# A change to a kernel

A Trainium2 kernel in Tile for eight cores. Each change is traced through the code before it is run; then its result is given, and at the end why.

## The inputs

From the reference program:

~~~python
D_MODEL = 2048
BATCH = 1
SEQ = 256
DEPTH = 1
GRID_W = 64
CTX_LEN = 256
SSM_HEADS = 32
SSM_HEAD_DIM = 64
D_SSM = SSM_HEADS * SSM_HEAD_DIM
SSM_GROUPS = 8
D_STATE = 128
CONV_W = 5
CHUNK = 128
D_CONV_CH = D_SSM + 2 * SSM_GROUPS * D_STATE
ATTN_HEADS = 16
KV_HEADS = 4
HEAD_DIM = 128
D_ATTN = ATTN_HEADS * HEAD_DIM
D_KV = KV_HEADS * HEAD_DIM
ROPE_THETA = 10000.0
Q_BLOCK = 128
D_FF = -(-(8 * D_MODEL) // (3 * 256)) * 256
N_MOD = 6
EPS = 1e-6
PROJ_SIZES = (D_SSM, D_CONV_CH, 2 * SSM_HEADS, D_ATTN, D_KV, D_KV, 2 * D_MODEL)
D_IN = sum(PROJ_SIZES)
kernel_name = 'hybrid_ssd_gqa_prefix_dit_block'
_drawn_inputs = setup_float32
def setup_float32(seed: int = 0) -> dict:
    key = jax.random.key(0)
    ks = jax.random.split(key, 24)
    f32 = jnp.float32
    def nrm(k, shape, fan_in, gain=1.0):
        return jax.random.normal(k, shape, f32) * (gain * fan_in ** -0.5)
    dt0 = jnp.exp(jax.random.uniform(ks[9], (DEPTH, 2, SSM_HEADS), f32,
                                     minval=float(np.log(1e-3)), maxval=float(np.log(1e-1))))
    dt_bias = dt0 + jnp.log(-jnp.expm1(-dt0))
    a_log = jnp.log(jax.random.uniform(ks[10], (DEPTH, 2, SSM_HEADS), f32, minval=1.0, maxval=16.0))
    return {
        'x': jax.random.normal(ks[0], (BATCH, SEQ, D_MODEL), f32),
        'c': jax.random.normal(ks[1], (BATCH, D_MODEL), f32),
        'ctx': jax.random.normal(ks[2], (BATCH, CTX_LEN, D_MODEL), f32),
        'c_ctx': jax.random.normal(ks[3], (D_MODEL,), f32),
        'w_mod': nrm(ks[4], (DEPTH, D_MODEL, N_MOD * D_MODEL), D_MODEL, 0.5),
        'b_mod': 0.02 * jax.random.normal(ks[5], (DEPTH, N_MOD * D_MODEL), f32),
        'norm1': 1.0 + 0.05 * jax.random.normal(ks[6], (DEPTH, D_MODEL), f32),
        'w_in': nrm(ks[7], (DEPTH, D_MODEL, D_IN), D_MODEL),
        'conv_w': nrm(ks[8], (DEPTH, CONV_W, D_CONV_CH), CONV_W),
        'conv_b': 0.02 * jax.random.normal(ks[11], (DEPTH, D_CONV_CH), f32),
        'dt_bias': dt_bias,
        'a_log': a_log,
        'd_skip': 1.0 + 0.1 * jax.random.normal(ks[12], (DEPTH, SSM_HEADS), f32),
        'ssm_norm': 1.0 + 0.05 * jax.random.normal(ks[13], (DEPTH, D_SSM), f32),
        'q_norm': 1.0 + 0.05 * jax.random.normal(ks[14], (DEPTH, HEAD_DIM), f32),
        'k_norm': 1.0 + 0.05 * jax.random.normal(ks[15], (DEPTH, HEAD_DIM), f32),
        'w_ssm_br': nrm(ks[16], (DEPTH, D_SSM, D_MODEL), D_SSM),
        'w_attn_br': nrm(ks[17], (DEPTH, D_ATTN, D_MODEL), D_ATTN),
        'w_o': nrm(ks[18], (DEPTH, D_MODEL, D_MODEL), D_MODEL),
        'norm2': 1.0 + 0.05 * jax.random.normal(ks[19], (DEPTH, D_MODEL), f32),
        'w_ffn_in': nrm(ks[20], (DEPTH, D_MODEL, 2 * D_FF), D_MODEL),
        'w_ffn_out': nrm(ks[21], (DEPTH, D_FF, D_MODEL), D_FF),
    }
def setup_float32(seed=0):
    import zlib
    import numpy as np
    out = dict(_drawn_inputs(seed))
    spreads = {}
    factors = {'ctx': 3.717,
     'norm1': 4.533,
     'conv_b': 8.0,
     'd_skip': 8.0,
     'ssm_norm': 6.292,
     'q_norm': 8.0,
     'k_norm': 8.0,
     'norm2': 3.816}
    for name, (base, spread) in spreads.items():
        noise = np.random.default_rng([zlib.crc32(name.encode()), seed]).standard_normal(out[name].shape)
        drawn = base * np.exp(spread * noise) if base else spread * noise
        out[name] = __import__('jax').numpy.asarray(drawn.astype(out[name].dtype))
    for name, factor in factors.items():
        out[name] = (out[name] * factor).astype(out[name].dtype)
    return out
def setup_inputs():
    return {k: jnp.asarray(v).astype(jnp.bfloat16) for k, v in setup_float32(0).items()}
~~~

## The kernel

This version passes the check below. Parts that the changes do not touch are left out, as marked.

~~~python
import contextlib
import ml_dtypes
import numpy as np
import concourse.bass as bass
from concourse import mybir
F32 = mybir.dt.float32
BF = mybir.dt.bfloat16
I32 = mybir.dt.int32
AF = mybir.ActivationFunctionType
ALU = mybir.AluOpType
C8 = ("core_a", "core_b", "hbm")
GROUPS = [list(range(8))]
EPS = 1e-6
KB = 1024
def input_shard_spec():
    return {
        "x": (None, None, C8),
        "ctx": (None, None, C8),
        "norm1": (None, C8),
        "norm2": (None, C8),
        "ssm_norm": (None, C8),
        "dt_bias": (None, None, C8),
# ... lines 23 to 29 left out
def _tables():
    s = np.arange(256)
    inv = np.power(np.float32(10000.0), -np.arange(32, dtype=np.float32) / np.float32(32)).astype(np.float32)
    ang = np.stack([(s // 64).astype(np.float32)[:, None] * inv, (s % 64).astype(np.float32)[:, None] * inv], axis=1)
    cos, sin = np.cos(ang).astype(np.float32), np.sin(ang).astype(np.float32)
    cf = np.stack([cos, cos], axis=2).reshape(256, 128)
    sf = np.stack([-sin, sin], axis=2).reshape(256, 128)
    rope = np.concatenate([cf, sf], axis=1).reshape(2, 128, 256).transpose(1, 0, 2)
    i = np.arange(128)
    u, t = i[:, None], i[None, :]
    tri = np.stack([(u <= t), (u >= t), (u > t), (u < t), np.ones((128, 128)), (u == t)], axis=1).astype(np.float32)
    return np.ascontiguousarray(rope), np.ascontiguousarray(tri).astype(ml_dtypes.bfloat16)
def kernel(tc, ins, outs):
    nc = tc.nc
    out = outs[0]
    V, S, G, T, Q = nc.vector, nc.scalar, nc.gpsimd, nc.tensor, nc.sync
# ... lines 46 to 51 left out
        def __init__(self, dsts):
            self.stack = contextlib.ExitStack()
            self.cc = self.stack.enter_context(tc.collective(replica_groups=GROUPS, shared_outs=dsts, sems=len(dsts)))
            self.n, self.waits = 0, []
        def send(self, dst, src, pattern="R p f -> S p R f"):
            sem = self.cc.sems[self.n]
            self.n += 1
            self.waits.append((sem, self.cc.remote_dma_broadcast_einops(dst, src, remote_sem=sem, repeat=pattern), dst))
        def wait(self):
            for sem, inc, dst in self.waits:
                self.cc.wait_inc(sem, inc, acquire=[dst])
            self.waits = []
        def allgather(self, dst, src, pattern="R p f -> S p R f"):
            self.send(dst, src, pattern)
            self.wait()
        def close(self):
            self.stack.close()
    with tc.sbuf_pool(name="w", bufs=1) as wp, tc.sbuf_pool(name="act", bufs=1) as ap, \
            tc.sbuf_pool(name="tmp", bufs=2) as tp, tc.psum_pool(name="pmm", bufs=4) as pm, \
            tc.psum_pool(name="ptr", bufs=2) as pt, tc.psum_pool(name="psm", bufs=2) as ps:
        def mm():
            return pm.tile([128, 512], F32, tag="mm", name="mmt")
        negh = ap.tile([128, 4], F32, name="negh")
        V.memset(negh[:], -0.5)
        def rsq(o, i, n):
            w = o.shape[-1]
            V.tensor_scalar(o, i, n * EPS, None, op0=ALU.add)
            G.tensor_tensor(o, o, negh[:, 0:w], op=ALU.pow)
        def rsqv(o, i, n, sc):
            nt = tp.tile([128, 4], F32, tag="nt", name="nt")
            x, y, t = nt[:, 0:1], nt[:, 1:2], nt[:, 2:3]
            V.tensor_scalar(x, i, n * EPS, None, op0=ALU.add)
            V.tensor_scalar(y.bitcast(I32), x.bitcast(I32), 1, None, op0=ALU.logical_shift_right)
            V.tensor_scalar(y.bitcast(I32), y.bitcast(I32), -1.0, float(0x5F3759DF), op0=ALU.mult, op1=ALU.add)
            V.tensor_scalar(x, x, -0.5, None, op0=ALU.mult)
            for it_ in range(3):
                V.scalar_tensor_tensor(t, y, x, y, op0=ALU.mult, op1=ALU.mult)
                V.scalar_tensor_tensor(y if it_ < 2 else o, t, 1.5, y, op0=ALU.add, op1=ALU.mult)
            if sc != 1.0:
                V.tensor_scalar(o, o, sc, None, op0=ALU.mult)
        def sig2(o, num, th):
            V.scalar_tensor_tensor(o, th, 1.0, num, op0=ALU.add, op1=ALU.mult)
        def sm():
            return ps.tile([128, 512], F32, tag="sm", name="smt")
        sent = []
        SYNC = mybir.DependencyInfo(mybir.DependencyClass.Sync, mybir.DependencyReason.DATA)
        ET = mybir.EngineType
        def after(ins_, on):
            tc.add_manual_dep(ins_.ins, on.ins.name, SYNC, reason="pace")
        def ld(dst, src, depth=2, on=None):
            ins_ = Q.dma_start(out=dst, in_=src)
            if depth and len(sent) >= depth:
                after(ins_, sent[-depth])
            if on is not None:
                after(ins_, on)
            sent.append(ins_)
        trib = ap.tile([128, 6, 128], BF, name="trib")
        sva = wp.tile([128, 128], BF, offset=129 * KB + 512, name="sva")
        svb = wp.tile([128, 128], BF, offset=129 * KB + 768, name="svb")
        svc = wp.tile([68, 128], BF, offset=130 * KB, name="svc")
        svn = wp.tile([2, 128], BF, offset=136 * KB, name="svn")
        xc = ap.tile([128, 4, 256], BF, name="xc")
        S.dma_start(out=xc[:, 2:4, :], in_=ins["x"][0, :, :].rearrange("(t p) n -> p t n", p=128))
        S.dma_start(out=sva[0:16, :], in_=ins["c"][0, :].rearrange("(k p) -> k p", p=128))
        S.dma_start(out=sva[16:32, :], in_=ins["c_ctx"][:].rearrange("(k p) -> k p", p=128))
        S.dma_start(out=xc[:, 0:2, :], in_=ins["ctx"][0, :, :].rearrange("(t p) n -> p t n", p=128))
        S.dma_start(out=sva[32:128, :], in_=ins["b_mod"][0, :].rearrange("(k p) -> k p", p=128))
        S.dma_start(out=trib[:], in_=tri_d[:])
        S.dma_start(out=svn[:], in_=ins["norm1"][0, :].rearrange("(j p) -> j p", p=128))
        rope = ap.tile([128, 2, 256], F32, name="rope")
        dtb = ap.tile([128, 8], BF, name="dtb")
        alg = ap.tile([128, 8], BF, name="alg")
        dsk = ap.tile([128, 4], BF, name="dsk")
        qkn = ap.tile([128, 2, 128], BF, name="qkn")
        wm1 = wp.tile([128, 16, 2, 256], BF, offset=76 * KB, name="wm1")
        wmod = ins["w_mod"][0, :, :].rearrange("(k p) (i n) -> p k i n", p=128, i=6)
        win = ins["w_in"][0, :, :].rearrange("(k p) n -> p k n", p=128)
        def load_cols(dst, c0, pidexpr, n, nsplit=1, on=None, depth=2):
            st = 16 // nsplit
            for kk in range(nsplit):
                ld(dst[:, kk * st:(kk + 1) * st, :], win[:, kk * st:(kk + 1) * st, bass.ds(pidexpr + c0, n)], on=on, depth=depth)
        wx = wp.tile([128, 16, 512], BF, offset=0, name="wx")
        wdt = wp.tile([128, 16, 64], BF, offset=16 * KB, name="wdt")
        wqkv = wp.tile([128, 16, 512], BF, offset=18 * KB, name="wqkv")
        wz = wp.tile([128, 16, 256], BF, offset=34 * KB, name="wz")
        wm2 = [wp.tile([128, 16, 256], BF, offset=(44 + 8 * i) * KB, name=f"wm2{i}") for i in range(4)]
# ... lines 138 to 152 left out
        idb = trib[:, 5, :]
        tri = ap.tile([128, 6, 128], F32, name="tri")
        idf = tri[:, 5, :]
        onesf = tri[:, 4, :]
        oneb = ap.tile([128, 128], BF, name="oneb")
        anegt = ap.tile([128, 8], F32, name="anegt")
        qks = ap.tile([128, 2, 128], F32, name="qks")
        ssq = ap.tile([128, 4], F32, name="ssq")
        ssg = ap.tile([128, 8, 4], F32, name="ssg")
        rx = ap.tile([128, 4], F32, name="rx")
        rdh = wp.tile([128, 4, 2, 128], BF, offset=125 * KB + 512, name="rdh")
        junk = wp.tile([128, 256], F32, offset=124 * KB + 512, name="junk")
        svx = wp.tile([128, 130], F32, offset=130 * KB + 256, name="svx")
        svy = ap.tile([128, 196], F32, name="svy")
        ssmn = ap.tile([128, 2], F32, name="ssmn")
        cvw = ap.tile([128, 6, 4], F32, name="cvw")
        bmodt = ap.tile([128, 6, 2], F32, name="bmodt")
        bmod = bmodt[:].rearrange("p i j -> p (i j)")
        norm2 = svy[:, 192:194]
        cs = ap.tile([128, 16, 4], BF, name="cs")
        cf = ap.tile([128, 16, 2], F32, name="cf")
        ce = ap.tile([128, 2, 32], F32, name="ce")
        mb = ap.tile([128, 2, 2, 2], F32, name="mb")
        hS = wp.tile([128, 2, 2, 256], BF, offset=127 * KB + 512, name="hS")
        hTj = [wp.tile([128, 8, 256], BF, offset=(108 + 4 * j) * KB + 128, name=f"hTx{j}") for j in range(2)]
        hTc = wp.tile([128, 8, 512], BF, offset=116 * KB + 128, name="hTc")
        xT = ap.tile([128, 2, 2, 128], BF, name="xT")
        manual = contextlib.ExitStack()
        manual.enter_context(tc.manual_schedule(engines={ET.DVE, ET.PE, ET.Activation}))
        if True:
# ... lines 183 to 186 left out
            svp = pt.tile([128, 1024], BF, tag="tr", name="svp")
# ... lines 188 to 202 left out
            def mod1(kh):
                for i in range(2):
                    for j in range(2):
                        o = kh * 16 + (i * 2 + j) * 4
                        for k in range(kh * 4, kh * 4 + 4):
                            T.matmul(mp1[:, o:o + 4], wm1[:, k, i, j * 128:(j + 1) * 128], cs[:, k, :], start=(k % 4 == 0), stop=(k % 4 == 3))
# ... lines 209 to 212 left out
            def scaled_tr(i):
                V.tensor_scalar(rdh[:, i, 0, :], idb, rx[:, i:i + 1], None, op0=ALU.mult)
                V.scalar_tensor_tensor(rdh[:, i, 1, :], idb, rx[:, i:i + 1], rdh[:, i, 0, :], op0=ALU.mult, op1=ALU.subtract)
                for j in range(2):
                    for v in range(2):
                        T.matmul(trj[j][:, i * 128:(i + 1) * 128], xc[:, i, j * 128:(j + 1) * 128], rdh[:, i, v, :], start=(v == 0), stop=(v == 1))
# ... lines 219 to 223 left out
            xTp = pt.tile([128, 1024], BF, tag="tr", name="xTp")
# ... lines 225 to 234 left out
            for n in range(2):
# ... lines 236 to 238 left out
                if n == 0:
                    for j in range(2):
                        ccf.send(hTj[j][:], hS[:, 0, j, :])
                else:
                    ccf.send(hTc[:], hS[:, 1, :, :].rearrange("p j t -> p (j t)"))
            ccf.wait()
            ccf.close()
            S.copy(xT[:].rearrange("p a b c -> p (a b c)"), xTp[:, 0:512])
            V.memset(oneb[:], 1.0)
            V.tensor_copy(tri[:], trib[:])
# ... lines 249 to 252 left out
            svq = pt.tile([128, 1024], BF, tag="tr", name="svq")
            T.transpose(svq[:, 0:128], svb[:], idb)
            T.transpose(svq[:, 128:196], svc[:], idb[0:68, 0:68])
            V.tensor_copy(svy[:], svq[:, 0:196])
            V.tensor_scalar(ssmn[:], svy[:, 194:196], 16.0, None, op0=ALU.mult)
# ... lines 258 to 260 left out
        def hk(k, lo, n):
            if lo < 256:
                return hTc[:, k // 2, (k % 2) * 256 + lo:(k % 2) * 256 + lo + n]
            return hTj[k % 2][:, k // 2, lo - 256:lo - 256 + n]
# ... lines 265 to 268 left out
        wg = wp.tile([128, 16, 512], BF, offset=76 * KB, name="wg")
# ... lines 270 to 275 left out
        wsab = wp.tile([128, 2, 16, 256], BF, offset=92 * KB + 128, name="wsab")
        wsb, wab = wsab[:, 0, :, :], wsab[:, 1, :, :]
        for nm, w in (("w_ssm_br", wsb), ("w_attn_br", wab)):
            for kh in range(2):
                ld(w[:, kh * 8:kh * 8 + 8, :], ins[nm][0, kh * 1024:kh * 1024 + 1024, :].rearrange("(k p) n -> p k n", p=128))
        for i in (3, 0, 1, 2):
            for kh in range(2):
                ld(wm2[i][:, kh * 8:kh * 8 + 8, :], wmod[:, kh * 8:kh * 8 + 8, 2 + i, bass.ds(pid * 256, 256)])
        fm = ap.tile([128, 4, 512], BF, name="fm")
        wds = ap.tile([128, 16, 2, 4], BF, name="wds")
        dt = ap.tile([128, 4, 8], F32, name="dt")
        dta = ap.tile([128, 4, 8], F32, name="dta")
        av = ap.tile([128, 4, 8], F32, name="av")
        avh = ap.tile([128, 2, 2, 8], BF, name="avh")
        dec = ap.tile([128, 80], F32, name="dec")
        dtw = ap.tile([128, 4, 8], F32, name="dtw")
        xtk = ap.tile([128, 4, 256], BF, name="xtk")
        btk = ap.tile([128, 4, 128], BF, name="btk")
        xk = ap.tile([128, 2, 256], BF, name="xk")
        zs = ap.tile([128, 2, 256], BF, name="zs")
        hst = ap.tile([128, 4, 256], BF, name="hst")
        M = ap.tile([128, 4, 512], BF, tag="Mx", bufs=1, name="M")
        vt = ap.tile([128, 4, 128], BF, name="vt")
        qT = ap.tile([128, 2, 4, 128], BF, name="qT")
        kT = ap.tile([128, 2, 512], BF, name="kT")
        yT = ap.tile([128, 2, 2, 128], BF, name="yT")
        oT = ap.tile([128, 512], BF, name="oT")
        mx = ap.tile([128, 4], F32, name="mx")
        sme = ap.tile([128, 4], F32, name="sme")
        sg = ap.tile([128, 4, 256], F32, name="sg")
        m2 = ap.tile([128, 4, 2], F32, name="m2")
        gt1h = ap.tile([128, 2], F32, name="gt1h")
        a2 = ap.tile([128, 2], F32, name="a2")
        gdg = tp.tile([128, 2, 128], F32, tag="t1k", bufs=3, name="gdg")
        triF, triB, sF, sB = (tri[:, n, :] for n in range(4))
        ysa = ap.tile([128, 4], F32, name="ysa")
        ssG = [ap.tile([8, 128], F32, name=f"ssG{i}") for i in range(2)]
        t = {}
        def hb4(a):
            return a.unsqueeze(2).to_broadcast([128, 4, 64])
        def x4(a):
            return a.rearrange("p (h q) -> p h q", h=4)
        def xs_mm(ch, t0, ks=range(16)):
            if (ch, t0) not in t:
                t[ch, t0] = mm()
            for k in ks:
                T.matmul(t[ch, t0][:, 0:256], wx[:, k, ch * 128:(ch + 1) * 128], hk(k, t0, 256), start=(k == 0), stop=(k == 15))
        def conv(ch, t0):
            def cw(w):
                return cvw[:, w, ch:ch + 1]
            u = t[ch, t0][:, 0:256]
            acc = tp.tile([128, 256], F32, tag="cv", bufs=4, name="acc")
            us = wp.tile([128, 256], F32, offset=(129 + (ch * 2 + t0 // 256) % 3) * KB + 512, name=f"us{ch}{t0}")
# ... lines 329 to 335 left out
        def conv2(c):
            ch, t0, acc = c
            ex = tp.tile([128, 256], F32, tag="cv", bufs=4, name="ex")
            S.activation(ex[:], acc[:], AF.Tanh)
            sig2(fm[:, ch, t0:t0 + 256], acc[:], ex[:])
        def dt_mm():
            t["dt"] = sm()
            for i in range(4):
                for k in range(16):
                    T.matmul(t["dt"][:, i * 8:i * 8 + 8], hk(k, i * 128, 128), wds[:, k, :, :].rearrange("p d h -> p (d h)"), start=(k == 0), stop=(k == 15))
        def softplus():
            V.tensor_tensor(dt[:], t["dt"][:, 0:32].rearrange("p (i c) -> p i c", i=4), dtb[:].unsqueeze(1).to_broadcast([128, 4, 8]), op=ALU.add)
            V.tensor_scalar(dta[:], dt[:], -1.0, None, op0=ALU.mult)
            V.tensor_tensor(dta[:], dta[:], dt[:], op=ALU.min)
            S.activation(dta[:], dta[:], AF.Exp)
            S.activation(dta[:], dta[:], AF.Ln, bias=1.0)
        def softplus2():
            V.scalar_tensor_tensor(dt[:], dt[:], 0.0, dta[:], op0=ALU.max, op1=ALU.add)
            V.tensor_tensor(av[:], dt[:], anegt[:].unsqueeze(1).to_broadcast([128, 4, 8]), op=ALU.mult)
            V.tensor_copy(avh[:, 0, :, :], av[:, 2:4, :])
            V.tensor_tensor(avh[:, 1, :, :], av[:, 2:4, :], avh[:, 0, :, :], op=ALU.subtract)
        def decay_mm():
            dcp = t["dc"] = sm()
            def cols(o, n):
                return dcp[:, o:o + n * 8].rearrange("p (i c) -> p i c", c=8)
            T.matmul(cols(0, 4)[:, :, 0:4], sF, av[:, :, 0:4], start=True, stop=True)
            T.matmul(cols(0, 4)[:, :, 4:8], sB, av[:, :, 4:8], start=True, stop=True)
            T.matmul(cols(32, 2)[:, :, 0:4], triF, av[:, 2:4, 0:4], start=True, stop=True)
            T.matmul(cols(32, 2)[:, :, 4:8], triB, av[:, 2:4, 4:8], start=True, stop=True)
            T.matmul(dcp[:, 48:80], onesf, av[:].rearrange("p i c -> p (i c)"), start=True, stop=True)
        def decay_post():
            S.activation(dec[:], t["dc"][:, 0:80], AF.Exp)
            V.tensor_tensor(dtw[:], dec[:, 0:32].rearrange("p (i c) -> p i c", i=4), dt[:], op=ALU.mult)
            V.tensor_tensor(dtw[:, 0, 0:4], dtw[:, 0, 0:4], dec[:, 56:60], op=ALU.mult)
            V.tensor_tensor(dtw[:, 1, 4:8], dtw[:, 1, 4:8], dec[:, 52:56], op=ALU.mult)
        def xb_tr():
            xtp = pt.tile([128, 1024], BF, tag="tr", name="xtp")
            for i in (2, 3, 0, 1):
                for j in range(2):
                    T.transpose(xtp[:, (i * 2 + j) * 128:(i * 2 + j + 1) * 128], fm[:, j, i * 128:(i + 1) * 128], idb)
            V.tensor_copy(xtk[:].rearrange("p a b -> p (a b)"), xtp[:])
            btp = pt.tile([128, 1024], BF, tag="tr", name="btp")
            for i in range(4):
                T.transpose(btp[:, i * 128:(i + 1) * 128], fm[:, 2, i * 128:(i + 1) * 128], idb)
            S.copy(btk[:].rearrange("p a b -> p (a b)"), btp[:, 0:512])
        def xw_pool():
            xw = t["xw"] = wp.tile([128, 6, 256], BF, offset=132 * KB + 512, name="xw")
            for n, (i, d) in enumerate(((0, 0), (1, 0), (0, 1), (1, 1), (2, 0), (3, 1))):
                G.tensor_tensor(x4(xw[:, n, :]), x4(xtk[:, i, :]), hb4(dtw[:, i, d * 4:d * 4 + 4]), op=ALU.mult)
            for it in range(2):
                G.tensor_tensor(x4(xk[:, it, :]), x4(xtk[:, 2 + it, :]), hb4(dsk[:]), op=ALU.mult)
        def xd_dve():
            xd = t["xd"] = wp.tile([128, 4, 256], BF, offset=136 * KB + 512, name="xd")
            for it in range(2):
                for d in range(2):
                    V.tensor_tensor(x4(xd[:, it * 2 + d, :]), x4(xtk[:, 2 + it, :]), hb4(dt[:, 2 + it, d * 4:d * 4 + 4]), op=ALU.mult)
        def g_mm():
            gp = t["gp"] = sm()
            Gm = t["Gm"] = wp.tile([128, 4, 128], BF, offset=138 * KB + 512, name="Gm")
            for it in range(2):
                T.matmul(gp[:, it * 128:(it + 1) * 128], fm[:, 2, 256 + it * 128:384 + it * 128], fm[:, 3, 256 + it * 128:384 + it * 128], start=True, stop=True)
        def g_post():
            gp, Gm = t["gp"], t["Gm"]
            for it in range(2):
                for d in range(2):
                    V.tensor_tensor(Gm[:, it * 2 + d, :], gp[:, it * 128:(it + 1) * 128], tri[:, d, :], op=ALU.mult)
        def seg_rh(n):
            it, d = n // 2, n % 2
            for v in range(2):
                rh = t["rh", n, v] = tp.tile([128, 4, 128], BF, tag=f"rh{v}", bufs=2, name="rh")
                (G if v else V).tensor_tensor(rh[:], trib[:, d, :].unsqueeze(1).to_broadcast([128, 4, 128]),
                                              avh[:, v, it, d * 4:d * 4 + 4].unsqueeze(2).to_broadcast([128, 4, 128]), op=ALU.mult)
        def seg(n):
            ep = mm()
            for v in range(2):
                T.matmul(ep[:], trib[:, 2 + n % 2, :], t["rh", n, v][:].rearrange("p a b -> p (a b)"), start=(v == 0), stop=(v == 1))
            E = t["E", n] = tp.tile([128, 512], BF, tag="E", name="E")
            S.activation(E[:], ep[:], AF.Exp)
        def seg2(n):
            V.tensor_tensor(M[:, n, :].rearrange("p (h t) -> p h t", h=4), t["E", n][:].rearrange("p (h t) -> p h t", h=4),
                            t["Gm"][:, n, :].unsqueeze(1).to_broadcast([128, 4, 128]), op=ALU.mult)
        def z_mm():
            t["z"] = mm()
            for it in range(2):
                for k in range(16):
                    T.matmul(t["z"][:, it * 256:(it + 1) * 256], hk(k, 256 + it * 128, 128), wz[:, k, :], start=(k == 0), stop=(k == 15))
        def z_post():
            ze = tp.tile([128, 512], F32, tag="t2k", bufs=2, name="ze")
            S.activation(ze[:], t["z"][:], AF.Tanh, scale=0.5)
            sig2(zs[:].rearrange("p a b -> p (a b)"), t["z"][:], ze[:])
        qkb = wp.tile([128, 2, 2, 3, 128], BF, offset=124 * KB + 512, name="qkb")
        kcb = wp.tile([128, 2, 2, 128], BF, offset=128 * KB + 512, name="kcb")
        def qkv_mm(i):
            c0 = 0 if i >= 2 else 256
            pq = t["pq", i] = mm()
            for k in range(16):
                T.matmul(pq[:, c0:512], hk(k, i * 128, 128), wqkv[:, k, c0:512], start=(k == 0), stop=(k == 15))
        def qkv_sq(i):
            pq = t["pq", i]
            hs = 0 if i >= 2 else 2
            qv = pq[:, 0:384].rearrange("p (h d) -> p h d", h=3)
            sq3 = tp.tile([128, 3], F32, tag="sq3", name="sq3")
            rq = t["rq", i] = tp.tile([128, 3], F32, tag="rq", name="rq")
            jk = wp.tile([128, 128], BF, offset=127 * KB + 512, name=f"jk{i}")
            for h in range(hs, 3):
                S.activation(jk[:], qv[:, h, :], AF.Square, accum_out=sq3[:, h:h + 1])
            S.copy(vt[:, i, :], pq[:, 384:512])
            G.tensor_scalar(rq[:, hs:3], sq3[:, hs:3], 128 * EPS, None, op0=ALU.add)
            G.tensor_tensor(rq[:, hs:3], rq[:, hs:3], negh[:, hs:3], op=ALU.pow)
        def kc_post(i):
            pq, rq = t["pq", i], t["rq", i]
            kf = tp.tile([128, 128], F32, tag="ssr", name="kf")
            V.scalar_tensor_tensor(kf[:], pq[:, 256:384], rq[:, 2:3], qks[:, 1, :], op0=ALU.mult, op1=ALU.mult)
            G.tensor_copy(kcb[:, 0, i, :], kf[:])
            G.tensor_tensor(kcb[:, 1, i, :], kf[:], kcb[:, 0, i, :], op=ALU.subtract)
        def qk_post_a(i):
            pq, rq, it = t["pq", i], t["rq", i], i - 2
            qv = pq[:, 0:384].rearrange("p (h d) -> p h d", h=3)
            tq = tp.tile([128, 3, 128], F32, tag="t15", bufs=3, name="tq")
            for h in range(3):
                V.scalar_tensor_tensor(tq[:, h, :], qv[:, h, :], rq[:, h:h + 1], qks[:, h // 2, :], op0=ALU.mult, op1=ALU.mult)
            t1 = t["t1", i] = wp.tile([128, 3, 128], F32, offset=(129 + i - 2) * KB + 512 * (i - 1), name=f"t1{i}")
            t2 = t["t2", i] = tp.tile([128, 3, 128], F32, tag="t15", bufs=3, name="t2")
            V.tensor_tensor(t1[:], tq[:], rope[:, it, 0:128].unsqueeze(1).to_broadcast([128, 3, 128]), op=ALU.mult)
            def half(a, x):
                return a.rearrange("p h (a f c) -> p h a f c", a=2, f=2)[:, :, :, x, :]
# ... lines 462 to 465 left out
        def qk_post_b(i):
            t1, t2, it = t["t1", i], t["t2", i], i - 2
            V.tensor_tensor(t1[:], t1[:], t2[:], op=ALU.add)
            S.copy(qkb[:, 0, it, :, :], t1[:])
        def qk_post_c(i):
            t1, it = t["t1", i], i - 2
            V.tensor_tensor(qkb[:, 1, it, :, :], t1[:], qkb[:, 0, it, :, :], op=ALU.subtract)
        def qk_tr(v):
            qkp = pt.tile([128, 1024], BF, tag="tr", name="qkp")
            for it in range(2):
                T.transpose(qkp[:, it * 128:(it + 1) * 128], kcb[:, v, it, :], idb)
            for it in range(2):
                T.transpose(qkp[:, (2 + it) * 128:(3 + it) * 128], qkb[:, v, it, 2, :], idb)
            for it in range(2):
                for h in range(2):
                    o = 4 + h * 2 + it
                    T.transpose(qkp[:, o * 128:(o + 1) * 128], qkb[:, v, it, h, :], idb)
            (S.copy if v == 0 else V.tensor_copy)(kT[:, v, :], qkp[:, 0:512])
            S.copy(qT[:, v, :, :].rearrange("p a b -> p (a b)"), qkp[:, 512:1024])
        def state_mm():
            xw = t["xw"]
            h0p = t["h0"] = mm()
            for d in range(2):
                for i in range(2):
                    T.matmul(h0p[:, d * 256:(d + 1) * 256], btk[:, i, :], xw[:, d * 2 + i, :], start=(i == 0), stop=(i == 1))
            sxp = t["sx"] = mm()
            T.matmul(sxp[:, 0:256], btk[:, 2, :], xw[:, 4, :], start=True, stop=True)
            T.matmul(sxp[:, 256:512], btk[:, 3, :], xw[:, 5, :], start=True, stop=True)
        def state_post():
            h0p, sxp = t["h0"], t["sx"]
            S.copy(hst[:, 0:2, :].rearrange("p a b -> p (a b)"), h0p[:])
            htm = tp.tile([128, 2, 256], F32, tag="t2k", bufs=2, name="htm")
            V.tensor_tensor(x4(htm[:, 0, :]), x4(h0p[:, 256:512]), hb4(dec[:, 76:80]), op=ALU.mult)
            V.tensor_tensor(hst[:, 2, :], htm[:, 0, :], sxp[:, 256:512], op=ALU.add)
            V.tensor_tensor(x4(htm[:, 1, :]), x4(h0p[:, 0:256]), hb4(dec[:, 64:68]), op=ALU.mult)
            V.tensor_tensor(hst[:, 3, :], htm[:, 1, :], sxp[:, 0:256], op=ALU.add)
        def y_mm(it):
            xd = t["xd"]
            yp = t["yp", it] = mm()
            for h in range(4):
                o = slice(h * 64, h * 64 + 64)
                for d in range(2):
                    T.matmul(yp[:, o], M[:, it * 2 + d, h * 128:(h + 1) * 128], xd[:, it * 2 + d, o], start=(d == 0), stop=False)
                T.matmul(yp[:, o], idb, xk[:, it, o], start=False, stop=True)
            yo = t["yo", it] = mm()
            CT = fm[:, 3, 256 + it * 128:384 + it * 128]
            T.matmul(yo[:, 0:256], CT, hst[:, 0 if it == 0 else 3, :], start=True, stop=True)
            T.matmul(yo[:, 256:512], CT, hst[:, 2 if it == 0 else 1, :], start=True, stop=True)
        def y_post(it):
            yp, yo = t["yp", it], t["yo", it]
            ya = t["ya", it] = tp.tile([128, 2, 256], F32, tag="t2k", bufs=2, name="ya")
            for d in range(2):
                V.tensor_tensor(x4(ya[:, d, :]), x4(yo[:, d * 256:(d + 1) * 256]), hb4(dec[:, 32 + it * 8 + d * 4:36 + it * 8 + d * 4]), op=ALU.mult)
            V.tensor_tensor(ya[:, 0, :], ya[:, 0, :], ya[:, 1, :], op=ALU.add)
            V.tensor_tensor(ya[:, 0, :], ya[:, 0, :], yp[:, 0:256], op=ALU.add)
            (V if it else G).tensor_tensor(ya[:, 0, :], ya[:, 0, :], zs[:, it, :], op=ALU.mult)
            S.activation(ya[:, 1, :], ya[:, 0, :], AF.Square, accum_out=ysa[:, it:it + 1])
        yGs = []
        def y_norm():
            rsq(ysa[:, 2:4], ysa[:, 0:2], 1024)
        def y_norm_b():
            for it in range(2):
                yb = t["yb", it] = tp.tile([128, 256], BF, tag="t5", bufs=4, name="yb")
                V.tensor_scalar(yb[:], t["ya", it][:, 0, :], ysa[:, 2 + it:3 + it], None, op0=ALU.mult)
        def y_out():
            ytp = pt.tile([128, 1024], BF, tag="tr", name="ytp")
            for it in range(2):
                for j in range(2):
                    o = (it * 2 + j) * 128
                    T.transpose(ytp[:, o:o + 128], t["yb", it][:, j * 128:(j + 1) * 128], idb)
            yv = ytp[:, 0:512].rearrange("p (i j t) -> p i j t", i=2, j=2)
            V.tensor_scalar(yT[:, :, 0, :], yv[:, :, 0, :], ssmn[:, 0:1], None, op0=ALU.mult)
            S.activation(yT[:, :, 1, :], yv[:, :, 1, :], AF.Copy, scale=ssmn[:, 1:2])
            for it in range(2):
                t["cc"].send(yGs[it][:], yT[:, it, :, :].rearrange("p j t -> p (j t)"))
            t["cc"].wait()
        def open_mid():
            yGs.extend(wp.tile([128, 8, 256], BF, offset=(132 + 4 * it) * KB + 512, name=f"yG{it}") for it in range(2))
            t["oG"] = wp.tile([128, 8, 512], BF, offset=108 * KB + 128, name="oG")
            t["mGa"] = wp.tile([128, 2, 8, 256], BF, offset=116 * KB + 128, name="mGa")
            t["xaGa"] = wp.tile([128, 2, 8, 258], BF, offset=84 * KB, name="xaGa")
            dsts = [yGs[0][:], yGs[1][:], t["oG"][:], t["mGa"][:, 0, :, :], t["mGa"][:, 1, :, :]]
            for th in range(2):
                dsts += [t["xaGa"][:, th, :, :], ssG[th][:]]
            t["cc"] = Gathers(dsts)
        def score(g):
            if "PP" not in t:
                t["PP"] = wp.tile([128, 8, 512], BF, offset=124 * KB + 512, name="PP")
            P = t["PP"][:, 0:4, :]
            sp = mm()
            for n, (a, b) in enumerate(((0, 0), (0, 1), (1, 0))):
                T.matmul(sp[:], qT[:, a, g, :], kT[:, b, :], start=(n == 0), stop=(n == 2))
            V.tensor_reduce(mx[:, g:g + 1], sp[:], axis=mybir.AxisListType.X, op=ALU.max, negate=True)
            S.activation(P[:, g, :], sp[:], AF.Exp, bias=mx[:, g:g + 1], accum_out=sme[:, g:g + 1])
        def soft_diag(g):
            if "dg" not in t:
                t["dg"] = tp.tile([128, 4, 128], BF, tag="rh1", bufs=2, name="dg")
            V.reciprocal(sme[:, g:g + 1], sme[:, g:g + 1])
            V.tensor_scalar(t["dg"][:, g, :], idb, sme[:, g:g + 1], None, op0=ALU.mult)
        def pt_mm(g):
            P, PT, dg = t["PP"][:, 0:4, :], t["PP"][:, 4:8, :], t["dg"]
            pp = mm()
            for kt in range(4):
                T.matmul(pp[:, kt * 128:(kt + 1) * 128], P[:, g, kt * 128:(kt + 1) * 128], dg[:, g, :], start=True, stop=True)
            S.copy(PT[:, :, g * 128:(g + 1) * 128], pp[:].rearrange("p (k q) -> p k q", k=4))
        def pv():
            PT = t["PP"][:, 4:8, :]
            ao = mm()
            for kt in range(4):
                T.matmul(ao[:], vt[:, kt, :], PT[:, kt, :], start=(kt == 0), stop=(kt == 3))
            t["oTc"] = S.copy(oT[:], ao[:])
            t["cc"].allgather(t["oG"][:], oT[:])
        def gate(n):
            gq = t["gq", n] = mm() if n < 2 else sm()
            for k in range(16):
                T.matmul(gq[:, 0:256], wg[:, k, n * 128:(n + 1) * 128], hk(k, 256, 256), start=(k == 0), stop=(k == 15))
        def gate_post(n):
            S.activation(sg[:, n, :], t["gq", n][:, 0:256], AF.Tanh, scale=0.5)
        def mod2_steps():
            t["mp2"] = sm()
            for i in (3, 0, 1, 2):
                for j in range(2):
                    o = i * 2 + j
                    for k in range(16):
                        T.matmul(t["mp2"][:, o * 2:o * 2 + 2], wm2[i][:, k, j * 128:(j + 1) * 128], cs[:, k, 0:4:2], start=(k == 0), stop=(k == 15))
                        yield
        def mod2_post():
            mp2 = t["mp2"]
            m2f = m2[:].rearrange("p a b -> p (a b)")
            V.tensor_tensor(m2f, mp2[:, 0:16:2], bmod[:, 4:12], op=ALU.add)
            V.tensor_tensor(m2f, mp2[:, 1:16:2], m2f, op=ALU.add)
            V.tensor_scalar(gt1h[:], m2[:, 0, :], 0.5, None, op0=ALU.mult)
            V.scalar_tensor_tensor(a2[:], m2[:, 2, :], 1.0, norm2, op0=ALU.add, op1=ALU.mult)
            for j in range(2):
                V.tensor_scalar(gdg[:, j, :], idf, m2[:, 3, j:j + 1], 0.5, op0=ALU.mult, op1=ALU.mult)
        def gt2_bcast():
            gt2b = t["gt2b"] = wp.tile([128, 256], F32, offset=130 * KB + 512, name="gt2b")
            gbp = sm()
            T.matmul(gbp[:, 0:256], onesf, gdg[:].rearrange("p j n -> p (j n)"), start=True, stop=True)
            S.copy(gt2b[:], gbp[:, 0:256])
        if True:
            ev, od = range(0, 16, 2), range(1, 16, 2)
# ... lines 608 to 624 left out
            softplus()
            gate(0)
            xb_tr()
            softplus2()
            gate(1)
            g_mm()
            decay_mm()
# ... lines 632 to 635 left out
            g_post()
            gate_post(0)
            gate_post(1)
            qkv_mm(2)
            seg(0)
# ... lines 641 to 654 left out
            qk_post_b(2)
            qk_post_c(2)
            qkv_mm(0)
            qkv_sq(3)
# ... lines 659 to 665 left out
            state_post()
            gate(2)
            qk_post_b(3)
            y_mm(0)
            y_post(0)
            y_mm(1)
            qk_post_c(3)
            gate(3)
            gate_post(2)
            y_post(1)
            qk_tr(0)
            qk_tr(1)
            score(0)
            y_norm()
            open_mid()
            score(1)
            soft_diag(0)
            score(2)
            y_norm_b()
            soft_diag(1)
            score(3)
            gate_post(3)
            y_out()
            pt_mm(0)
            pt_mm(1)
            soft_diag(2)
            pt_mm(2)
            soft_diag(3)
            pt_mm(3)
            pv()
        wf = wp.tile([128, 16, 1408], BF, offset=0, name="wf")
        wfi = ins["w_ffn_in"][0, :, :].rearrange("(k p) n -> p k n", p=128)
        wo = wp.tile([128, 16, 256], BF, offset=76 * KB, name="wo")
        def ld_wf(c0, c1, u, d0, nk, on=None):
            for k in range(0, 16, nk):
                ld(wf[:, k:k + nk, d0:d0 + c1 - c0], wfi[:, k:k + nk, bass.ds(pid * 704 + (u * 5632 + c0), c1 - c0)], on=on)
# ... lines 702 to 706 left out
        w1 = wp.tile([128, 8, 5, 256], BF, offset=44 * KB, name="w1")
        w2 = wp.tile([64, 8, 256], BF, offset=64 * KB, name="w2")
        wfo = ins["w_ffn_out"][0, :, :].rearrange("(r f) n -> r f n", r=8)
        def load_w1(on):
            for r in range(8):
                ld(w1[:, r, :, :], wfo[r, 0:640, :].rearrange("(i p) n -> p i n", p=128), on=on)
            ld(w2[:], wfo[:, 640:704, :].rearrange("r p n -> p r n"))
        mGa, xaGa = t["mGa"], t["xaGa"]
        hids = [wp.tile([128, 6, 128], BF, offset=124 * KB + 512 + 1536 * i, name=f"hid{i}") for i in range(2)]
        xmk = [wp.tile([128, 256], F32, offset=(127 + i) * KB + 512, name=f"xmk{i}") for i in range(2)]
        rbs = [wp.tile([128, 128], F32, offset=129 * KB + 512 + 512 * i, name=f"rb{i}") for i in range(2)]
        xmm = ap.tile([128, 4, 256], F32, tag="Mx", bufs=1, name="xmm")
        xms = [xmm[:, i, :].rearrange("p (j t) -> p j t", j=2) for i in range(2)]
        fGa = wp.tile([128, 8, 256], BF, offset=132 * KB + 512, name="fGa")
        fGb = [wp.tile([128, 8, 128], BF, offset=(136 + 2 * i) * KB + 512, name=f"fGb{i}") for i in range(2)]
        xas = [ap.tile([128, 2, 129], BF, name=f"xa{i}") for i in range(2)]
        def branch(th, n):
            w = wsb if n < 2 else wab
            j = n % 2
            if ("bp", th) not in t:
                t["bp", th] = mm()
            if n >= 2:
                oGv = t["oG"][:].rearrange("p r (h i t) -> p r h i t", h=2, i=2)
            for k in range(16):
                rhs = yGs[th][:, k // 2, (k % 2) * 128:(k % 2) * 128 + 128] if n < 2 else oGv[:, k // 2, k % 2, th, :]
                next(m2s, None)
                next(m2s, None)
                T.matmul(t["bp", th][:, n * 128:(n + 1) * 128], w[:, k, j * 128:(j + 1) * 128], rhs, start=(k == 0), stop=(k == 15))
        def merge(th):
            mt = tp.tile([128, 4, 128], F32, tag="t2k", bufs=2, name="mt")
            sig2(mt[:], t["bp", th][:].rearrange("p (n t) -> p n t", n=4), sg[:, :, th * 128:(th + 1) * 128])
            mb2 = tp.tile([128, 2, 128], BF, tag="t5", bufs=4, name="mb2")
            V.tensor_tensor(mb2[:], mt[:, 0:2, :], mt[:, 2:4, :], op=ALU.add)
            t["cc"].allgather(mGa[:, th, :, :], mb2[:].rearrange("p j t -> p (j t)"))
        def wo_mm(th):
            t["op", th] = mm()
            for j in range(2):
                for k in range(16):
                    T.matmul(t["op", th][:, j * 128:(j + 1) * 128], wo[:, k, j * 128:(j + 1) * 128], mGa[:, th, k // 2, (k % 2) * 128:(k % 2) * 128 + 128], start=(k == 0), stop=(k == 15))
        def mid_post(th):
            xm, xa = xms[th], xas[th]
            sqb = t["sqb", th] = tp.tile([128, 2, 128], BF, tag="t5", bufs=4, name="sqb")
            for j in range(2):
                V.scalar_tensor_tensor(xm[:, j, :], t["op", th][:, j * 128:(j + 1) * 128], gt1h[:, j:j + 1], xT[:, j, th, :], op0=ALU.mult, op1=ALU.add)
                V.tensor_scalar(xa[:, j, 0:128], xm[:, j, :], a2[:, j:j + 1], None, op0=ALU.mult)
                V.tensor_copy(xa[:, j, 128:129], m2[:, 1, j:j + 1])
            S.activation(sqb[:], xm, AF.Square)
        def sums(th):
            sqb = t["sqb", th]
            sp2 = sm()
            for j in range(2):
                T.matmul(sp2[:, 0:128], oneb[:], sqb[:, j, :], start=(j == 0), stop=(j == 1))
            ssr = tp.tile([1, 128], F32, tag="ssr", name="ssr")
# ... lines 760 to 762 left out
            t["cc"].wait()
            xkp = sm()
            for j in range(2):
                T.transpose(xkp[:, j * 128:(j + 1) * 128], xms[th][:, j, :], idf)
            S.copy(xmk[th][:], xkp[:, 0:256])
        def norm(th):
            rp = sm()
            T.matmul(rp[:, 256:257], ssG[th][:], tri[0:8, 4, 0:1], start=True, stop=True)
            rs = tp.tile([128, 2], F32, tag="ys", name="rs")
            V.tensor_copy(rs[:, 0:1], rp[:, 256:257])
            rsqv(rs[:, 1:2], rs[:, 0:1], 2048, 1.0)
            rdg = t["rdg", th] = tp.tile([128, 128], F32, tag="ssr", name="rdg")
            V.tensor_scalar(rdg[:], idf, rs[:, 1:2], 2048 ** 0.5, op0=ALU.mult, op1=ALU.mult)
        def norm2b(th):
            rp = sm()
            T.matmul(rp[:, 0:128], onesf, t["rdg", th][:], start=True, stop=True)
            V.tensor_copy(rbs[th][:], rp[:, 0:128])
        def ffn_mm(th, i):
            fp = t["fp", th, i] = mm()
            for u in range(1 if i == 5 else 2):
                for k in range(16):
                    w0 = u * 768 + i * 128
                    last = T.matmul(fp[:, u * 256:u * 256 + 129], wf[:, k, w0:w0 + 128], xaGa[:, th, k // 2, (k % 2) * 129:(k % 2) * 129 + 129], start=(k == 0), stop=(k == 15))
            return last
        def ffn_post(th, i):
            hid, rb, n = hids[th], rbs[th], (1 if i == 5 else 2)
            fv = t["fp", th, i][:].rearrange("p (u t) -> p u t", u=2)
            bs = tp.tile([128, 3], F32, tag="bs", name="bs")
            tgu = tp.tile([128, 2, 128], F32, tag="t1k", bufs=3, name="tgu")
            sl = tp.tile([128, 128], F32, tag="t5", bufs=4, name="sl")
            V.tensor_tensor(tgu[:, 0:n, :], fv[:, 0:n, 0:128], rb[:].unsqueeze(1).to_broadcast([128, n, 128]), op=ALU.mult)
            V.tensor_copy(bs[:, 0:n], fv[:, 0:n, 128:129].rearrange("p u t -> p (u t)"))
            V.tensor_scalar(bs[:, 2:3], fv[:, 0, 128:129], 0.5, None, op0=ALU.mult)
            pe = 128 if i < 5 else 64
            if i < 5:
                S.activation(tgu[:, 1, :], tgu[:, 1, :], AF.Identity, bias=bs[:, 1:2])
            else:
                S.activation(tgu[0:64, 1, :], tgu[64:128, 0, :], AF.Identity, bias=bs[64:128, 0:1])
            S.activation(sl[0:pe, :], tgu[0:pe, 0, :], AF.Tanh, bias=bs[0:pe, 2:3], scale=0.5)
            V.scalar_tensor_tensor(tgu[0:pe, 0, :], tgu[0:pe, 0, :], bs[0:pe, 0:1], tgu[0:pe, 1, :], op0=ALU.add, op1=ALU.mult)
            sig2(hid[0:pe, i, :], tgu[0:pe, 0, :], sl[0:pe, :])
        def hid_ag(th):
            ccb.send(hG1[th][:], hids[th][:, 0:5, :].rearrange("p i t -> p (i t)"))
            ccb.send(hG2[th][:], hids[th][0:64, 5, :])
            ccb.wait()
        def out_mm(th, lo, hi, fG):
            fo = mm()
            for r in range(8):
                for i in range(5):
                    T.matmul(fo[:, lo:hi], hG1[th][:, r, i * 128:(i + 1) * 128], w1[:, r, i, lo:hi], start=(r == 0 and i == 0), stop=False)
            for r in range(8):
                T.matmul(fo[:, lo:hi], hG2[th][:, r, :], w2[:, r, lo:hi], start=False, stop=(r == 7))
            ft = tp.tile([128, 256], F32, tag="t1k", bufs=3, name="ft")
            V.tensor_tensor(ft[:, lo:hi], fo[:, lo:hi], t["gt2b"][:, lo:hi], op=ALU.mult)
            fb = tp.tile([128, 256], BF, tag="t5", bufs=4, name="fb")
            V.tensor_tensor(fb[:, lo:hi], ft[:, lo:hi], xmk[th][:, lo:hi], op=ALU.add)
            ccb.allgather(fG[:], fb[:, lo:hi])
        if True:
            m2s = mod2_steps()
            ld_wf(256, 640, 1, 1024, 4, t["oTc"])
            ld_wf(640, 704, 1, 704, 16)
            branch(0, 0)
            branch(0, 1)
            branch(1, 0)
            branch(1, 1)
            mod2_post()
            branch(0, 2)
            branch(0, 3)
            merge(0)
# ... lines 832 to 840 left out
            hG1 = [wp.tile([128, 8, 640], BF, offset=(92 + 10 * i) * KB + 128, name=f"hG1{i}") for i in range(2)]
            hG2 = [wp.tile([64, 8, 128], BF, offset=(112 + 2 * i) * KB + 128, name=f"hG2{i}") for i in range(2)]
# ... lines 843 to 880 left out
~~~

## The check

Each version is built for the chip and then run in the instruction-level simulator with its race detector on. The run must end, and the outputs must be finite and agree with the reference within bounds. A version can fail by a data race, a semaphore race, a deadlock, NaN or inf, wrong values, a read of memory that it has not written, or a refusal by the build. The simulator fills memory that was never written with NaN and refuses most reads of bytes that still belong to an earlier tile. Tile gives a tile its slot at its first write; tiles of one tag take their slots in the order in which the code first writes them, while other ready work may be reordered; a deadlock over slots is found when the kernel is built. The race detector takes semaphore waits and drains, with what follows from them, as order. Queue order serves between TensorE's matmuls and transposes, except in the row-tile case below; on another engine it does not order a compute instruction's write after an earlier compute instruction's read, whatever the distance. It also counts as data races, when nothing orders them, two engines on one PSUM bank and 32-partition quadrant, reads included; two matmuls from different row tiles of one tiling mode into one bank and quadrant; and two Pool instructions in which different Q7 cores both read or both write the same 16 partitions, the cores being counted from each operand's start partition. A wait on an engine's compute instruction covers its earlier compute instructions. Most reads of SBUF or PSUM bytes last written under another tensor's name are refused, padding included.

## Change 1, to the kernel above

~~~diff
--- before.py
+++ after.py
@@ -71,8 +71,9 @@
             tc.psum_pool(name="ptr", bufs=2) as pt, tc.psum_pool(name="psm", bufs=2) as ps:
         def mm():
             return pm.tile([128, 512], F32, tag="mm", name="mmt")
-        negh = ap.tile([128, 4], F32, name="negh")
-        V.memset(negh[:], -0.5)
+        negh = ap.tile([128, 5], F32, name="negh")
+        V.memset(negh[:, 0:4], -0.5)
+        V.memset(negh[:, 4:5], -1.0)
         def rsq(o, i, n):
             w = o.shape[-1]
             V.tensor_scalar(o, i, n * EPS, None, op0=ALU.add)
@@ -278,7 +279,7 @@
         for nm, w in (("w_ssm_br", wsb), ("w_attn_br", wab)):
             for kh in range(2):
                 ld(w[:, kh * 8:kh * 8 + 8, :], ins[nm][0, kh * 1024:kh * 1024 + 1024, :].rearrange("(k p) n -> p k n", p=128))
-        for i in (3, 0, 1, 2):
+        for i in range(4):
             for kh in range(2):
                 ld(wm2[i][:, kh * 8:kh * 8 + 8, :], wmod[:, kh * 8:kh * 8 + 8, 2 + i, bass.ds(pid * 256, 256)])
         fm = ap.tile([128, 4, 512], BF, name="fm")
@@ -512,10 +513,12 @@
             T.matmul(yo[:, 0:256], CT, hst[:, 0 if it == 0 else 3, :], start=True, stop=True)
             T.matmul(yo[:, 256:512], CT, hst[:, 2 if it == 0 else 1, :], start=True, stop=True)
         def y_post(it):
-            yp, yo = t["yp", it], t["yo", it]
+            yo = t["yo", it]
             ya = t["ya", it] = tp.tile([128, 2, 256], F32, tag="t2k", bufs=2, name="ya")
             for d in range(2):
                 V.tensor_tensor(x4(ya[:, d, :]), x4(yo[:, d * 256:(d + 1) * 256]), hb4(dec[:, 32 + it * 8 + d * 4:36 + it * 8 + d * 4]), op=ALU.mult)
+        def y_post_b(it):
+            ya, yp = t["ya", it], t["yp", it]
             V.tensor_tensor(ya[:, 0, :], ya[:, 0, :], ya[:, 1, :], op=ALU.add)
             V.tensor_tensor(ya[:, 0, :], ya[:, 0, :], yp[:, 0:256], op=ALU.add)
             (V if it else G).tensor_tensor(ya[:, 0, :], ya[:, 0, :], zs[:, it, :], op=ALU.mult)
@@ -560,14 +563,17 @@
         def soft_diag(g):
             if "dg" not in t:
                 t["dg"] = tp.tile([128, 4, 128], BF, tag="rh1", bufs=2, name="dg")
-            V.reciprocal(sme[:, g:g + 1], sme[:, g:g + 1])
-            V.tensor_scalar(t["dg"][:, g, :], idb, sme[:, g:g + 1], None, op0=ALU.mult)
+            if g < 3:
+                G.tensor_tensor(sme[:, g:g + 1], sme[:, g:g + 1], negh[:, 4:5], op=ALU.pow)
+            else:
+                V.reciprocal(sme[:, g:g + 1], sme[:, g:g + 1])
+            (G if g < 3 else V).tensor_scalar(t["dg"][:, g, :], idb, sme[:, g:g + 1], None, op0=ALU.mult)
         def pt_mm(g):
             P, PT, dg = t["PP"][:, 0:4, :], t["PP"][:, 4:8, :], t["dg"]
             pp = mm()
             for kt in range(4):
                 T.matmul(pp[:, kt * 128:(kt + 1) * 128], P[:, g, kt * 128:(kt + 1) * 128], dg[:, g, :], start=True, stop=True)
-            S.copy(PT[:, :, g * 128:(g + 1) * 128], pp[:].rearrange("p (k q) -> p k q", k=4))
+            (S.copy if g % 2 else V.tensor_copy)(PT[:, :, g * 128:(g + 1) * 128], pp[:].rearrange("p (k q) -> p k q", k=4))
         def pv():
             PT = t["PP"][:, 4:8, :]
             ao = mm()
@@ -575,20 +581,26 @@
                 T.matmul(ao[:], vt[:, kt, :], PT[:, kt, :], start=(kt == 0), stop=(kt == 3))
             t["oTc"] = S.copy(oT[:], ao[:])
             t["cc"].allgather(t["oG"][:], oT[:])
-        def gate(n):
-            gq = t["gq", n] = mm() if n < 2 else sm()
-            for k in range(16):
+        def gate(n, ks=range(16)):
+            if ("gq", n) not in t:
+                t["gq", n] = mm() if n < 2 else sm()
+            gq = t["gq", n]
+            for k in ks:
                 T.matmul(gq[:, 0:256], wg[:, k, n * 128:(n + 1) * 128], hk(k, 256, 256), start=(k == 0), stop=(k == 15))
         def gate_post(n):
             S.activation(sg[:, n, :], t["gq", n][:, 0:256], AF.Tanh, scale=0.5)
         def mod2_steps():
             t["mp2"] = sm()
-            for i in (3, 0, 1, 2):
+            for i in (0, 1, 2, 3):
                 for j in range(2):
                     o = i * 2 + j
                     for k in range(16):
                         T.matmul(t["mp2"][:, o * 2:o * 2 + 2], wm2[i][:, k, j * 128:(j + 1) * 128], cs[:, k, 0:4:2], start=(k == 0), stop=(k == 15))
                         yield
+        m2s = mod2_steps()
+        def mods(n):
+            for _ in range(n):
+                next(m2s, None)
         def mod2_post():
             mp2 = t["mp2"]
             m2f = m2[:].rearrange("p a b -> p (a b)")
@@ -668,31 +680,42 @@
             qk_post_b(3)
             y_mm(0)
             y_post(0)
+            qk_post_c(3)
+            y_post_b(0)
             y_mm(1)
-            qk_post_c(3)
-            gate(3)
+            qk_tr(0)
+            gate(3, range(8))
+            y_post(1)
+            y_post_b(1)
+            qk_tr(1)
+            gate(3, range(8, 16))
             gate_post(2)
-            y_post(1)
-            qk_tr(0)
-            qk_tr(1)
             score(0)
+            mods(16)
             y_norm()
             open_mid()
             score(1)
+            mods(16)
             soft_diag(0)
             score(2)
+            mods(16)
+            soft_diag(1)
             y_norm_b()
-            soft_diag(1)
             score(3)
-            gate_post(3)
+            mods(16)
             y_out()
             pt_mm(0)
             pt_mm(1)
             soft_diag(2)
+            mods(8)
             pt_mm(2)
+            mods(24)
             soft_diag(3)
             pt_mm(3)
+            gate_post(3)
+            mods(32)
             pv()
+            mod2_post()
         wf = wp.tile([128, 16, 1408], BF, offset=0, name="wf")
         wfi = ins["w_ffn_in"][0, :, :].rearrange("(k p) n -> p k n", p=128)
         wo = wp.tile([128, 16, 256], BF, offset=76 * KB, name="wo")
@@ -729,8 +752,6 @@
                 oGv = t["oG"][:].rearrange("p r (h i t) -> p r h i t", h=2, i=2)
             for k in range(16):
                 rhs = yGs[th][:, k // 2, (k % 2) * 128:(k % 2) * 128 + 128] if n < 2 else oGv[:, k // 2, k % 2, th, :]
-                next(m2s, None)
-                next(m2s, None)
                 T.matmul(t["bp", th][:, n * 128:(n + 1) * 128], w[:, k, j * 128:(j + 1) * 128], rhs, start=(k == 0), stop=(k == 15))
         def merge(th):
             mt = tp.tile([128, 4, 128], F32, tag="t2k", bufs=2, name="mt")
@@ -818,14 +839,12 @@
             V.tensor_tensor(fb[:, lo:hi], ft[:, lo:hi], xmk[th][:, lo:hi], op=ALU.add)
             ccb.allgather(fG[:], fb[:, lo:hi])
         if True:
-            m2s = mod2_steps()
             ld_wf(256, 640, 1, 1024, 4, t["oTc"])
             ld_wf(640, 704, 1, 704, 16)
             branch(0, 0)
             branch(0, 1)
             branch(1, 0)
             branch(1, 1)
-            mod2_post()
             branch(0, 2)
             branch(0, 3)
             merge(0)
~~~

### Trace

1. The hunks in order.
 - `negh` goes from [128,4] to [128,5] F32; column 4 is set to -1.0.
 - The `wm2` loads run in the order 0..3.
 - `y_post` splits into `y_post` and `y_post_b`; `ya` keeps tag t2k.
 - `soft_diag(0..2)` moves to Pool (`sme`, `dg` in tag rh1).
 - `pt_mm(0)` and `pt_mm(2)` evacuate with VectorE into `PT`.
 - `gate` takes a range of k; `gate(3)` is split in halves.
 - `mod2_steps` runs in order 0..3, driven by `mods(n)`; `mp2` is in PSUM tag sm.
 - The schedule is reordered and `mod2_post` follows `pv`.
 - The `next(m2s, None)` calls, the old `m2s` and the old `mod2_post` call go.

2. `negh`. A row grows from 16 to 20 bytes, both inside one 32-byte allocation unit. Are all columns written? `negh[:, 0:4]` gets -0.5 and `negh[:, 4:5]` gets -1.0. `rsq` reads `negh[:, 0:w]` with w = 2 in the printed call; `qkv_sq` reads `negh[:, hs:3]`. Both stay in columns 0..3, so the old readers still get -0.5.

3. `wm2` order. Tile i still takes `wmod` index 2 + i at offset (44+8i) KB, so only the arrival order moves. Matmul `o = i * 2 + j` still writes columns 2o and 2o+1, the layout `mod2_post` reads with `mp2[:, 0:16:2]` and `[:, 1:16:2]`. Could PE now wait on a load that needs later work? The loads are issued in code before `fm`, and the printed `after` edges point only to earlier sends. Their bytes, 44 to 76 KB, lie above `wz` (34 to 42 KB) and below `wg` at 76 KB. Lines 270 to 275 are left out, but the passing `gate(0)` already consumes `wg`. No edge to later PE work is visible.

4. Count of modulation matmuls. The generator yields after each matmul, so n calls issue n of them: 16+16+16+16+8+24+32 = 128, equal to 4·2·16. The first call writes columns 0:2 with `start=True`; call 65 is i=2, j=0, k=0; call 128 is i=3, j=1, k=15 with `stop=True`. `mod2_post` comes after the last. Nothing is short.

5. Does pausing in mid group lose a sum? `mods(8)` stops in a group at k=7, and `pt_mm(2)` follows. The Trainium skill's PSUM page states that a `first_mm` matmul clears bits over its whole 2 KiB bank in the quadrants written. `mp2` is [128,512] F32, a bank of its own, and `pp` comes from another pool and bank. Inside `mp2` groups run one after another. `gate(3)` likewise pauses at k=7 while `qk_tr(1)` transposes into a ptr bank; its second half has k=8..15, `start` false. The sums survive.

6. Slots of tag sm, bufs 2. The visible sequence is `gp`, `dc`, gate(2), gate(3), `mp2`. The first `mods(16)` needs the slot of gate(2), whose only reader `gate_post(2)` now stands before `score(0)`, and gate(3)'s matmuls stand before it. gate(3) keeps the other slot until `gate_post(3)`. Does any `sm()` fall between `mp2` and `mod2_post`? Scores, `pt_mm` and `pv` call `mm()`; `y_out` uses `pt`. None does, so no cycle arises there.

7. Slots of tag mm, bufs 4. `y_mm(0)` and `y_mm(1)` take four tiles; `y_post(0)` and `y_post_b(0)` stand before `y_mm(1)`, so `yp`, `yo` of it=0 have their readers in front. `score(0)` can reuse the slot of `yp` 0. The tiles before, `h0` and `sx`, are read by `state_post` earlier. Later `pp` tiles are each evacuated before four more are needed. The manual order on DVE, PE and Activation has no backward need.

8. Tag t2k, bufs 2: `ya` 0 and `ya` 1 are first written in the same order as before, after `htm`, and read last in `y_norm_b`; `mt` comes later. In `y_post_b(0)`, the first read of `ya[:, 1, :]` follows both products of `y_post(0)`. The DVE work between them, `qk_post_c(3)`, touches `t1` and `qkb` only.

9. `qk_tr` moved up. `qk_tr(0)` reads `qkb[:, 0, ...]`, written by `qk_post_b(2)` and `(3)`, both earlier; `qk_tr(1)` reads `qkb[:, 1, ...]` from `qk_post_c(2)` and `(3)`, now both before it. Of tag tr only `xtp`, `btp` precede and both are copied out. In `qk_tr(1)` VectorE and ScalarE read one bank; Tile's bank tracking serializes two engines there.

10. Pool `soft_diag`. Operands are SBUF: `sme`, `negh`, `idb`, `dg`; none is PSUM, which Pool cannot reach. `sme` is an Exp sum whose maximum term is 1, so it lies between about 1 and 512, and `pow` with -1 is its finite reciprocal. Both Pool instructions start at partition 0, so each core works on its own 16 partitions; the read of `sme` after the in-place `pow` is a dependency Tile tracks. ScalarE's `accum_out` for g+1 is another column. `dg` column 3 comes from VectorE, disjoint bytes. The first `dg` write is g=0 on Pool, after the rh1 tiles, whose readers are the `seg` matmuls. Can Pool be stuck behind `t["cc"].wait()` in `y_out` before `soft_diag(2)`? The sends it waits on read `yT`, which needs nothing from `soft_diag(2)`.

11. VectorE evacuation into `PT`. One PSUM source, bf16 SBUF output, shape [128,4,128] on both sides. `PP` at 124.5 to 132.5 KB covers old `qkb`, `kcb` and `t1`. Does VectorE's first `PT` write wait for their readers? `PP` is first written by `score(0)`, and `pp` depends through PE on those Exp results, so the order follows. g=0..3 fill separate column ranges, and `pv` reads after all.

12. `wg` and `xaGa`. `xaGa` at 84 KB covers the upper half of `wg`. Both halves of `gate(3)` stand before `open_mid`, and the `hk` reads of hT bytes under `oG` do too. `gate_post(3)` reads only PSUM and writes `sg`, needed by `merge`, later.

13. `mod2_post` after `pv`. It reads `bmod` and `norm2`, written early, and writes `m2`, `gt1h`, `a2`, `gdg`. `gdg` remains first of the printed t1k tiles. The old position was also ahead of `merge(0)`. `branch` without its `next` calls still issues all 16 matmuls per n.

14. No fault was found. The riskiest new access is `mp2` taking gate(2)'s bank in mid attention; it is closed by `gate_post(2)` placed before the first `mods(16)`, with the total of 128 calls completing before `mod2_post`. The forecast is that the version runs through with the same values up to rounding.

Verdict before the run: it passes the check (chance of passing: 88 in 100).

### Result

The version passed the check.

## Why change 1 passed

A near version was refused by the build:

~~~text
AssertionError: tensor_scalar on nc.gpsimd: op0=divide and op1=bypass must each be one of bypass, add, subtract, mult, max, min, is_equal, is_gt, is_ge, is_le, is_lt, the Pool engine's TENSOR_SCALAR op set (neuron-cc: NCC_IXCG966 "Instruction engine check failed (Pool)"; a bit-vector op pair is a Vector-engine-only form there, NCC_IBIR766). not_equal and the bit-vector ops run on nc.vector.tensor_scalar; divide, pow, mod and abs_max on neither engine's tensor_scalar
~~~

From that version to this one:

~~~diff
--- before.py
+++ after.py
@@ -72,6 +72,7 @@
         def mm():
             return pm.tile([128, 512], F32, tag="mm", name="mmt")
-        negh = ap.tile([128, 4], F32, name="negh")
-        V.memset(negh[:], -0.5)
+        negh = ap.tile([128, 5], F32, name="negh")
+        V.memset(negh[:, 0:4], -0.5)
+        V.memset(negh[:, 4:5], -1.0)
         def rsq(o, i, n):
             w = o.shape[-1]
@@ -563,5 +564,9 @@
             if "dg" not in t:
                 t["dg"] = tp.tile([128, 4, 128], BF, tag="rh1", bufs=2, name="dg")
-            (V if g == 3 else G).tensor_scalar(t["dg"][:, g, :], idb, sme[:, g:g + 1], None, op0=ALU.divide)
+            if g < 3:
+                G.tensor_tensor(sme[:, g:g + 1], sme[:, g:g + 1], negh[:, 4:5], op=ALU.pow)
+            else:
+                V.reciprocal(sme[:, g:g + 1], sme[:, g:g + 1])
+            (G if g < 3 else V).tensor_scalar(t["dg"][:, g, :], idb, sme[:, g:g + 1], None, op0=ALU.mult)
         def pt_mm(g):
             P, PT, dg = t["PP"][:, 0:4, :], t["PP"][:, 4:8, :], t["dg"]
~~~

The softmax normalisation for g = 0 to 2 moves from VectorE to Pool, and the place where that most easily breaks is the operation chosen there. The near version formed the diagonal in one Pool instruction, `tensor_scalar(..., op0=ALU.divide)`. The build refused it: by the message, Pool's `tensor_scalar` takes neither `divide` nor `pow`, and VectorE's takes neither as well, so g = 3 would have been no better.

This version forms the reciprocal first, with `G.tensor_tensor(sme[:, g:g + 1], sme[:, g:g + 1], negh[:, 4:5], op=ALU.pow)`. That is a different instruction, one that `rsq` and `qkv_sq` already issue on Pool with `negh`. The exponent comes from `V.memset(negh[:, 4:5], -1.0)`, while columns 0 to 3 keep -0.5 for the old readers. The diagonal then needs only `op0=ALU.mult`, which is in the message's list.

The rest holds by count. The `mods` calls sum to 128, the generator's 4·2·16 matmuls, before `mod2_post`. `mp2` takes a bank of tag `sm` after `gate_post(2)` has been placed ahead of the first `mods(16)`, and no other `sm()` is called until `mod2_post`.

On a chip. No chip run of this version is shown, and a pass in the simulator leaves that open.

The trace in hindsight. The forecast was right. Step 10 decided it, though it tested memory, value range and core mapping and left the question of whether Pool takes the two operations unasked; the message and the `pow` lines of `rsq` and `qkv_sq` answer it. Its statement that the readers of the rh1 tiles are the `seg` matmuls agrees with the printed code. Its closing question rests on a wrong premise: `t["cc"].wait()` only declares the counts that the semaphores will gain and itself holds no engine, so Pool is not stuck behind it at `soft_diag(2)`; this core's later accesses to the buffers in `acquire=[dst]` wait. Step 9 is false in "Of tag tr only `xtp`, `btp` precede": `svp`, `xTp` and `svq` are printed earlier under the same tag; of these, the copies of `xTp` into `xT` and of `svq` into `svy` are printed, and the reads of `svp` are not. Step 4's sum, 16+16+16+16+8+24+32 = 128, recounts correctly. Step 6's slot order agrees with the printed calls. Step 3 leaned on left-out lines 270 to 275 for `wg`; the pass settles for the build and the simulator that the loads and slots do not deadlock.

To carry over. When elementwise work moves from VectorE to Pool, check each ALU operation against the set that Pool takes for that instruction form: here `divide` in `tensor_scalar` is refused, while `pow` in `tensor_tensor` and `mult` in `tensor_scalar` build.
